# A change to a kernel

A Trainium2 kernel in Tile. Each change is traced through the code before it is run; then its result is given, and at the end why.

## The reference

~~~python
import numpy as np
def setup_inputs():
    B, N = 8, 2176
    return {
        "a": np.random.randn(B, N, N).astype(np.float32),
        "b": np.random.randn(B, N, N).astype(np.float32),
    }
def reference(a, b):
    prod = np.matmul(a, b)
    traces = np.diagonal(prod, axis1=1, axis2=2).sum(axis=-1)
    return traces.astype(np.float32)
import numpy as _np_drawn
_drawn = setup_inputs
def setup_inputs():
    _np_drawn.random.seed(228853995)
    return _drawn()
~~~

## The kernel

This version passes the check below.

~~~python
from contextlib import ExitStack
import concourse.bass as bass
import concourse.tile as tile
from concourse import mybir
from concourse._compat import with_exitstack
class Counted:
    def __init__(self, nc, name):
        self.sem, self.count = nc.alloc_semaphore(name), 0
    def by(self, ins, n=1):
        ins.then_inc(self.sem, n)
        self.count += n
        return self.count
@with_exitstack
def kernel_body(
    ctx: ExitStack,
    tc: tile.TileContext,
    a: bass.AP,
    b: bass.AP,
    out: bass.AP,
):
    nc = tc.nc
    P = 128
    BATCH, N, N2 = a.shape
    assert N == N2 and N % P == 0
    NT = N // P
    SIX, FIVE = 6, 5
    TWICE = 2 * SIX
    assert TWICE + FIVE == NT
    LAST = BATCH - 1
    bf16 = mybir.dt.bfloat16
    f32 = mybir.dt.float32
    MUL, ADD = mybir.AluOpType.mult, mybir.AluOpType.add
    SLOTS = 3
    HALF = 8 * P
    const = ctx.enter_context(tc.tile_pool(name="const", bufs=1))
    big = ctx.enter_context(tc.tile_pool(name="big", bufs=1))
    psum = ctx.enter_context(tc.tile_pool(name="psum", bufs=1, space=bass.MemoryType.PSUM))
    at = big.tile([P, NT, N], bf16, tag="at")
    a_six = big.tile([P, TWICE, N], bf16, tag="a_six")
    b_six = big.tile([P, TWICE, N], bf16, tag="b_six")
    five = big.tile([P, FIVE, N], bf16, tag="five")
    identity32 = const.tile([P, P], f32, tag="identity32")
    identity16 = const.tile([P, P], bf16, tag="identity16")
    ones = const.tile([P, 1], f32, tag="ones")
    sums = const.tile([P, 2 * LAST], f32, tag="sums")
    late = const.tile([P, 8], f32, tag="late")
    diagonal = const.tile([P, P], bf16, tag="diagonal")
    result = const.tile([P, BATCH], f32, tag="result")
    slots = [psum.tile([P, 8, P], f32, tag=f"aT{k}", name=f"aT{k}") for k in range(SLOTS)]
    trace_ps = psum.tile([P, P], f32, tag="trace")
    total = psum.tile([1, 2 * LAST + 1], f32, tag="total")
    groups = [(0, SIX), (SIX * P, SIX), (TWICE * P, FIVE)]
    def tiles_of(rows, start, m):
        words = rows.bitcast(f32)
        dst = at[:, :, start:start + P * m].rearrange("q v (p r) -> q v p r", r=m)
        pairs, singles = [], []
        for first, bm in groups:
            v = first // P
            if bm % 2 == 0:
                for t in range(bm // 2):
                    pairs.append((v + 2 * t, first // 2 + t, bm // 2))
            else:
                singles += [(v + r, first + r, bm) for r in range(bm)]
        for v, c0, step in pairs:
            yield (
                [(f32, r, words[:, r, c0:c0 + step * (P - 1) + 1:step]) for r in range(m)],
                dst[:, v:v + 2, :, :],
                lambda ps: ps[:, 0:m, :].bitcast(bf16).rearrange("q r (p s) -> q s p r", s=2),
            )
        each = 16 // m
        for at0 in range(0, len(singles), each):
            some = singles[at0:at0 + each]
            yield (
                [
                    (bf16, n * m + r, rows[:, r, c0:c0 + step * (P - 1) + 1:step])
                    for n, (_, c0, step) in enumerate(some) for r in range(m)
                ],
                dst[:, some[0][0]:some[0][0] + len(some), :, :],
                lambda ps, k=len(some): ps.bitcast(bf16).rearrange("q a b -> q (a b)")[
                    :, 0:k * m * P
                ].rearrange("q (n r p) -> q n p r", r=m, p=P),
            )
    six_tiles = [
        t for g in range(2)
        for t in tiles_of(a_six[:, g * SIX:(g + 1) * SIX, :], g * SIX * P, SIX)
    ]
    five_tiles = list(tiles_of(five, TWICE * P, FIVE))
    tiles = five_tiles + six_tiles
    EACH, HEAD = len(tiles), len(five_tiles)
    SECOND = HEAD + len(six_tiles) // 2
    on_vector = [n for n in range(EACH) if n % 4 == 3]
    on_scalar = [n for n in range(EACH) if n % 4 != 3]
    def flat(t):
        return t.rearrange("p r k -> p (r k)")
    def six(src):
        return src[0:TWICE * P, :].rearrange("(g p r) k -> p g (r k)", g=2, r=SIX)
    def rows_of(src, start, m, r0, r1):
        return src[start:start + P * m, :].rearrange("(p r) k -> p (r k)", r=m)[:, r0 * N:r1 * N]
    by_twos = "p (g r) k -> p g (r k)"
    def last_b(v):
        if v < TWICE:
            return b_six[:, v, :]
        return five[:, v - TWICE, :]
    class Piece:
        def __init__(self, v0, v1, lo=0, hi=N, parts=((0, P),)):
            self.v0, self.v1, self.lo, self.hi, self.parts = v0, v1, lo, hi, parts
            t, base = (b_six, 0) if v0 < TWICE else (five, TWICE)
            start, m = next((s, m) for s, m in groups if s <= v0 * P < s + m * P)
            r0, r1 = v0 - start // P, v1 - start // P
            assert r1 <= m and (v1 - v0 == 1 or (lo, hi) == (0, N))
            self.dst = flat(t[:, v0 - base:v1 - base, :])[:, lo:hi + (v1 - v0 - 1) * N]
            src = b[LAST, start:start + P * m, :].rearrange("(p r) k -> p (r k)", r=m)
            self.src = src[:, r0 * N + lo:(r1 - 1) * N + hi]
    pieces = [
        Piece(0, 6), Piece(6, 10), Piece(10, 12), Piece(12, 14), Piece(14, 15, parts=((0, 8), (8, 120), (120, P))),
        Piece(15, 16),
        Piece(16, 17, 6 * P, N), Piece(16, 17, 2 * P, 6 * P), Piece(16, 17, 0, 2 * P),
    ]
    shares = [
        (0, N, 0), (0, N, 0), (0, 0, 7), (0, 0, 6), (0, N, 0), (HALF, N, 2),
        (6 * P, 11 * P, 0), (0, 0, 0), (0, 0, 0),
    ]
    words, middle = flat(b_six[:, 0:2, :].bitcast(f32)), N // 2
    nc.scalar.dma_start(out=words, in_=rows_of(a[0], TWICE * P, FIVE, 0, 1))
    nc.scalar.copy(out=five[:, 0, :middle], in_=words[:, :middle])
    nc.vector.tensor_copy(out=five[:, 0, middle:], in_=words[:, middle:])
    with tc.tile_critical(no_gpsimd_drain=True) as section:
        def counted(name):
            return Counted(nc, name)
        d_a6, d_a5, d_b6, d_b5 = (counted(f"load_{x}") for x in ("a6", "a5", "b6", "b5"))
        d_half = [counted(f"half{g}") for g in range(2)]
        d_late = [counted(f"late{n}") for n in range(len(pieces))]
        zeros, ready = counted("zeros"), counted("ready")
        moved, made = nc.alloc_semaphore("moved"), nc.alloc_semaphore("made")
        free = [nc.alloc_semaphore(f"free{k}") for k in range(SLOTS)]
        scalar_done, vector_done = counted("scalar_done"), counted("vector_done")
        product, early, added = counted("product"), counted("early"), counted("added")
        parts, summed, resulted = counted("parts"), counted("summed"), counted("resulted")
        stored, idle = counted("stored"), nc.alloc_semaphore("idle")
        gp = nc.gpsimd
        arrivals = []
        def fetch(count, dst, src, opens=0):
            reached = count.by(gp.dma_start(out=dst, in_=src), 16)
            if opens:
                arrivals.append((count.sem, reached, opens))
        for n in range(BATCH):
            if n == 0:
                fetch(d_a5, flat(five[:, 1:FIVE, :]), rows_of(a[0], TWICE * P, FIVE, 1, FIVE), 1)
            else:
                gp.wait_ge(product.sem, 2 * n - 1)
                fetch(d_a5, flat(five), rows_of(a[n], TWICE * P, FIVE, 0, FIVE), 1)
                gp.wait_ge(made, EACH * n)
            if n < LAST:
                fetch(d_a6, a_six.rearrange(by_twos, g=2), six(a[n]), 2)
            else:
                for g in range(2):
                    fetch(
                        d_half[g], flat(a_six[:, g * SIX:(g + 1) * SIX, :]),
                        rows_of(a[n], g * SIX * P, SIX, 0, SIX), 1,
                    )
            if n == 0:
                tc.wait_critical_data_deps()
                gp.wait_ge(zeros.sem, 2)
                for t in (identity32, identity16):
                    ready.by(gp.affine_select(
                        out=t, in_=t, compare_op=mybir.AluOpType.not_equal, fill=1.0, base=0,
                        pattern=[[-1, P]], channel_multiplier=1,
                    ))
            if n < LAST:
                gp.wait_ge(made, EACH * n + HEAD)
                fetch(d_b5, flat(five), rows_of(b[n], TWICE * P, FIVE, 0, FIVE))
                if n:
                    gp.wait_ge(product.sem, 2 * n)
                fetch(d_b6, b_six.rearrange(by_twos, g=2), six(b[n]))
                continue
            gp.wait_ge(product.sem, 2 * n)
            for k, piece in enumerate(pieces):
                if piece.v0 == TWICE:
                    gp.wait_ge(made, EACH * n + HEAD)
                for p0, p1 in piece.parts:
                    fetch(d_late[k], piece.dst[p0:p1], piece.src[p0:p1])
        for _ in range(20):
            gp.sem_inc(idle)
        gp.drain()
        sp = nc.sync
        for sem, reached, opens in arrivals:
            sp.wait_ge(sem, reached)
            sp.sem_inc(moved, opens)
        pe = nc.tensor
        pe.wait_ge(ready.sem, 3)
        for k in range(SLOTS):
            pe.sem_inc(free[k])
        with pe.Fori(0, BATCH):
            for n, (moves, _, _) in enumerate(tiles):
                if n in (0, HEAD, SECOND):
                    pe.wait_ge(moved, 1).then_inc(moved, -1)
                ps = slots[n % SLOTS]
                pe.wait_ge(free[n % SLOTS], 1).then_inc(free[n % SLOTS], -1)
                for dtype, place, src in moves:
                    if dtype == f32:
                        last = pe.transpose(ps[:, place, :], src, identity32)
                    else:
                        ps16 = ps.bitcast(bf16).rearrange("q a b -> q (a b)")
                        last = pe.transpose(ps16[:, place * P:(place + 1) * P], src, identity16)
                last.then_inc(made, 1)
        pe.wait_ge(product.sem, 2 * LAST)
        early.by(pe.matmul(total[:, 0:2 * LAST], ones, sums, start=True, stop=True))
        pe.wait_ge(scalar_done.sem, BATCH)
        pe.wait_ge(vector_done.sem, BATCH)
        work = []
        for k, (piece, (lo, hi, more)) in enumerate(zip(pieces, shares)):
            mine = []
            for v in range(piece.v0, piece.v1):
                row = last_b(v)
                for c in range(piece.lo, piece.hi, P):
                    if not lo <= c < hi:
                        mine.append((k, at[:, v, c:c + P], row[:, c:c + P]))
            work += mine
            if more:
                x = at[:, piece.v1 - 1, :]
                work += [(k, x[:, 0:P], x[:, 0:4 * P])] * more
        waited, real = -1, [w for w in work if w[2].shape[-1] == P]
        for w in work:
            k, x, y = w
            if k != waited:
                pe.wait_ge(d_late[k].sem, d_late[k].count)
                waited = k
            if y.shape[-1] == P:
                ins = pe.matmul(trace_ps, x, y, start=w is real[0], stop=w is real[-1])
            else:
                pe.matmul(slots[0][:, 0:4, :], x, y, start=True, stop=True)
        added.by(ins)
        act = nc.scalar
        for n in range(BATCH):
            for t in on_scalar:
                _, dst, view = tiles[t]
                if t == on_scalar[0] and n:
                    act.wait_ge(product.sem, 2 * n)
                act.wait_ge(made, EACH * n + t + 1)
                ins = act.copy(out=dst, in_=view(slots[t % SLOTS]))
                if t != on_scalar[-1]:
                    ins.then_inc(free[t % SLOTS], 1)
                else:
                    scalar_done.by(ins)
        dve = nc.vector
        ready.by(dve.memset(ones, 1.0))
        for t in (identity32, identity16):
            zeros.by(dve.memset(t, 0.0))
        def multiply_reduce(x, y, acc, out=None):
            return dve.tensor_tensor_reduce(
                out=x if out is None else out, in0=x, in1=y, scale=1.0, scalar=0.0,
                op0=MUL, op1=ADD, accum_out=acc,
            )
        for n in range(BATCH):
            for t in on_vector:
                _, dst, view = tiles[t]
                if t == on_vector[0] and n:
                    dve.wait_ge(product.sem, 2 * n)
                dve.wait_ge(made, EACH * n + t + 1)
                ins = dve.tensor_copy(out=dst, in_=view(slots[t % SLOTS]))
                if t != on_vector[-1]:
                    ins.then_inc(free[t % SLOTS], 1)
                else:
                    vector_done.by(ins)
            dve.wait_ge(vector_done.sem, n + 1).then_inc(free[on_vector[-1] % SLOTS], 1)
            dve.wait_ge(scalar_done.sem, n + 1).then_inc(free[on_scalar[-1] % SLOTS], 1)
            if n == LAST:
                continue
            for k, (load, t, v0) in enumerate(((d_b5, five, TWICE), (d_b6, b_six, 0))):
                dve.wait_ge(load.sem, 16 * (n + 1))
                product.by(multiply_reduce(
                    flat(at[:, v0:v0 + t.shape[1], :]), flat(t), sums[:, 2 * n + k:2 * n + k + 1],
                ))
        dve.wait_ge(early.sem, 1)
        dve.reduce_sum(
            out=result[:1, 0:LAST],
            in_=total[:, 0:2 * LAST].rearrange("o (b n) -> o b n", n=2),
            axis=mybir.AxisListType.X,
        )
        cols = 0
        for k, (piece, (lo, hi, _)) in enumerate(zip(pieces, shares)):
            if hi > lo:
                dve.wait_ge(d_late[k].sem, d_late[k].count)
                t, base = (b_six, 0) if piece.v0 < TWICE else (five, TWICE)
                if piece.v1 - piece.v0 > 1:
                    x = flat(at[:, piece.v0:piece.v1, :])
                    y = flat(t[:, piece.v0 - base:piece.v1 - base, :])
                else:
                    x, y = at[:, piece.v0, lo:hi], last_b(piece.v0)[:, lo:hi]
                parts.by(multiply_reduce(x, y, late[:, cols:cols + 1]))
                cols += 1
        dve.wait_ge(added.sem, 1)
        parts.by(multiply_reduce(identity32, trace_ps, late[:, cols:cols + 1], out=diagonal))
        cols += 1
        for c in range(cols):
            pe.wait_ge(parts.sem, c + 1)
            ins = pe.matmul(
                total[:, 2 * LAST:], ones, late[:, c:c + 1], start=c == 0, stop=c == cols - 1,
            )
        summed.by(ins)
        dve.wait_ge(summed.sem, 1)
        resulted.by(dve.tensor_copy(out=result[:1, LAST:], in_=total[:, 2 * LAST:]))
        sp.wait_ge(resulted.sem, 1)
        stored.by(sp.dma_start(
            out=out.rearrange("(a b) -> a b", a=1), in_=result[:1, :],
        ), 16)
    landed = sp.to_reg(16)
    awaited = sp.wait_ge(stored.sem, landed).then_inc(stored.sem, 1)
    tc.add_manual_dep(
        awaited.ins, section.name,
        mybir.DependencyInfo(mybir.DependencyClass.NoSync, mybir.DependencyReason.DATA),
    )
_INS = ['a', 'b']
_OUTS = [((8,), 'float32')]
def kernel(**inputs):
    import numpy as _np
    import concourse.bacc as _bacc
    import concourse.tile as _tile
    from concourse import mybir as _mybir
    from concourse.bass_utils import run_bass_kernel_spmd as _run
    nc = _bacc.Bacc("TRN2", target_bir_lowering=False, num_devices=1)
    arrays, args = {}, []
    for name in _INS:
        a = _np.ascontiguousarray(inputs[name])
        if a.dtype.kind in "iu":
            a = a.astype(_np.int64)
        arrays[f"in_{name}_dram"] = a
        args.append(nc.dram_tensor(f"in_{name}_dram", a.shape, _mybir.dt.from_np(a.dtype), kind="ExternalInput").ap())
    for i, (shape, dtype) in enumerate(_OUTS):
        dt = _mybir.dt.from_np(_np.dtype(dtype))
        args.append(nc.dram_tensor(f"out_{i}_dram", shape, dt, kind="ExternalOutput").ap())
    with _tile.TileContext(nc) as tc:
        kernel_body(tc, *args)
    r = _run(nc, [arrays], core_ids=[0])
    got = tuple(r.results[0][f"out_{i}_dram"] for i in range(len(_OUTS)))
    return got[0]
~~~

## The check

Each version is built for the chip and then run in the instruction-level simulator with its race detector on. The run must end, and the outputs must be finite and agree with the reference within bounds. A version can fail by a data race, a semaphore race, a deadlock, NaN or inf, wrong values, a read of memory that it has not written, or a refusal by the build. The simulator fills memory that was never written with NaN and refuses most reads of bytes that still belong to an earlier tile. Tile gives a tile its slot at its first write; tiles of one tag take their slots in the order in which the code first writes them, while other ready work may be reordered; a deadlock over slots is found when the kernel is built.

## Change 1, to the kernel above

~~~diff
--- before.py
+++ after.py
@@ -48,6 +48,7 @@
     result = const.tile([P, BATCH], f32, tag="result")
     slots = [psum.tile([P, 8, P], f32, tag=f"aT{k}", name=f"aT{k}") for k in range(SLOTS)]
     trace_ps = psum.tile([P, P], f32, tag="trace")
+    near_ps = slots[1][:P // 2, 0, :P // 2]
     total = psum.tile([1, 2 * LAST + 1], f32, tag="total")
     groups = [(0, SIX), (SIX * P, SIX), (TWICE * P, FIVE)]
     def tiles_of(rows, start, m):
@@ -116,9 +117,10 @@
         Piece(15, 16),
         Piece(16, 17, 6 * P, N), Piece(16, 17, 2 * P, 6 * P), Piece(16, 17, 0, 2 * P),
     ]
+    NEAR = len(pieces) - 2
     shares = [
         (0, N, 0), (0, N, 0), (0, 0, 7), (0, 0, 6), (0, N, 0), (HALF, N, 2),
-        (6 * P, 11 * P, 0), (0, 0, 0), (0, 0, 0),
+        (7 * P, 11 * P, 0), (0, 0, 0), (0, 0, 0),
     ]
     words, middle = flat(b_six[:, 0:2, :].bitcast(f32)), N // 2
     nc.scalar.dma_start(out=words, in_=rows_of(a[0], TWICE * P, FIVE, 0, 1))
@@ -134,7 +136,8 @@
         moved, made = nc.alloc_semaphore("moved"), nc.alloc_semaphore("made")
         free = [nc.alloc_semaphore(f"free{k}") for k in range(SLOTS)]
         scalar_done, vector_done = counted("scalar_done"), counted("vector_done")
-        product, early, added = counted("product"), counted("early"), counted("added")
+        product, early = counted("product"), counted("early")
+        added = [counted(f"added{x}") for x in range(2)]
         parts, summed, resulted = counted("parts"), counted("summed"), counted("resulted")
         stored, idle = counted("stored"), nc.alloc_semaphore("idle")
         gp = nc.gpsimd
@@ -209,27 +212,33 @@
         pe.wait_ge(vector_done.sem, BATCH)
         work = []
         for k, (piece, (lo, hi, more)) in enumerate(zip(pieces, shares)):
-            mine = []
+            wide = P if k < NEAR else P // 2
             for v in range(piece.v0, piece.v1):
                 row = last_b(v)
-                for c in range(piece.lo, piece.hi, P):
+                for c in range(piece.lo, piece.hi, wide):
                     if not lo <= c < hi:
-                        mine.append((k, at[:, v, c:c + P], row[:, c:c + P]))
-            work += mine
+                        acc = trace_ps if k < NEAR else near_ps
+                        work.append((k, acc, at[:, v, c:c + wide], row[:, c:c + wide]))
             if more:
                 x = at[:, piece.v1 - 1, :]
-                work += [(k, x[:, 0:P], x[:, 0:4 * P])] * more
-        waited, real = -1, [w for w in work if w[2].shape[-1] == P]
+                work += [(k, None, x[:, 0:P], x[:, 0:4 * P])] * more
+        waited = -1
+        ends = [
+            (next(w for w in work if w[1] is acc), next(w for w in work[::-1] if w[1] is acc))
+            for acc in (trace_ps, near_ps)
+        ]
         for w in work:
-            k, x, y = w
+            k, acc, x, y = w
             if k != waited:
                 pe.wait_ge(d_late[k].sem, d_late[k].count)
                 waited = k
-            if y.shape[-1] == P:
-                ins = pe.matmul(trace_ps, x, y, start=w is real[0], stop=w is real[-1])
-            else:
+            if acc is None:
                 pe.matmul(slots[0][:, 0:4, :], x, y, start=True, stop=True)
-        added.by(ins)
+                continue
+            first, final = ends[k >= NEAR]
+            ins = pe.matmul(acc, x, y, start=w is first, stop=w is final)
+            if w is final:
+                added[k >= NEAR].by(ins)
         act = nc.scalar
         for n in range(BATCH):
             for t in on_scalar:
@@ -289,13 +298,20 @@
                     x, y = at[:, piece.v0, lo:hi], last_b(piece.v0)[:, lo:hi]
                 parts.by(multiply_reduce(x, y, late[:, cols:cols + 1]))
                 cols += 1
-        dve.wait_ge(added.sem, 1)
-        parts.by(multiply_reduce(identity32, trace_ps, late[:, cols:cols + 1], out=diagonal))
-        cols += 1
+        heights = [P] * cols
+        for done, acc in zip(added, (trace_ps, near_ps)):
+            h = acc.shape[0]
+            dve.wait_ge(done.sem, 1)
+            parts.by(multiply_reduce(
+                identity32[:h, :h], acc, late[:h, cols:cols + 1], out=diagonal[:h, :h],
+            ))
+            heights.append(h)
+            cols += 1
         for c in range(cols):
             pe.wait_ge(parts.sem, c + 1)
             ins = pe.matmul(
-                total[:, 2 * LAST:], ones, late[:, c:c + 1], start=c == 0, stop=c == cols - 1,
+                total[:, 2 * LAST:], ones[:heights[c]], late[:heights[c], c:c + 1],
+                start=c == 0, stop=c == cols - 1,
             )
         summed.by(ins)
         dve.wait_ge(summed.sem, 1)
~~~

### Trace

1. Hunks in order.
- `near_ps = slots[1][:P // 2, 0, :P // 2]`: a 64x64 f32 view of PSUM tile `aT1`.
- `NEAR = len(pieces) - 2` = 7. The share of piece 6 goes from `(6P, 11P)` to `(7P, 11P)`.
- `added` becomes two semaphores.
- Work tuples gain an accumulator. Pieces 7 and 8 use width 64 and `near_ps`. `ends` finds the first and last matmul of each accumulator.
- The DVE tail reduces both accumulators into `late` and `diagonal`. The last matmuls take `heights[c]` partitions.

2. PSUM space. Each slot is 8 x 128 x 4 = 4096 bytes, two banks, so three slots take six banks. `trace` and `total` take one each, eight in all. `near_ps` adds no tile. Its columns `0:64` at index 0 lie in the first bank of slot 1.

3. Who last uses slot 1? With m = 6 there are 3 + 3 pair tiles, and 5 singles at `each` = 2 give 3, so 9 tiles. With m = 5 there are 6 + 2 = 8. `EACH` = 26, `HEAD` = 8, `SECOND` = 17. Slot 1 holds tiles 1, 4, ..., 19, 22, 25. Tile 25 has 25 % 4 = 1, so it is the last ScalarE tile, and its copy does `scalar_done.by(ins)`. PE executes `pe.wait_ge(scalar_done.sem, BATCH)` before any work matmul, so the last read of slot 1 has completed. Tile 22 (ScalarE) and tile 19 (VectorE) signalled `free[1]`, which PE waited on before refilling the slot. The view is free when `near_ps` is first written.

4. Do the fillers touch that bank? They write `slots[0][:, 0:4, :]`, 512 f32, the first bank of slot 0. It is a different bank from `near_ps`.

5. Accumulation flags. Trace entries have k from 0 to 6 and near entries k = 7 and 8, so the groups run one after the other in different banks. `ends` uses object identity. Each real tuple is created once, and repeated tuples are fillers with `acc` None, skipped by `continue`. Near: k = 7 gives c = 256, 320, ..., 704, eight matmuls; k = 8 gives c = 0, 64, 128, 192, four. The first has `start`, the twelfth `stop`. By the Trainium skill's PSUM page, the start clears written bits for that bank and the quadrants written, here 0 and 1, and all twelve write the same 64x64. No stale sum remains.

6. Shapes and coverage. lhsT is `[128, 64]`, rhs `[128, 64]`, output `[64, 64]` from partition 0. The diagonal of each block holds the sums for columns c to c + 63. In row 16, PE takes 6P and 11P to 16P, VectorE takes 7P to 10P inclusive, and the near pieces take 0 to 6P. Every column occurs once. VectorE overwrites `at[:, 16, 7P:11P]` in place, and PE reads no column there. The fillers of k = 5 read `at[:, 15, 0:4P]`, while VectorE writes from 8P up.

7. Input arrival. PE waits on `d_late[k]` whenever k changes, so k = 7 and k = 8 each get their own wait on the full count of 16. `added[0]` rises on the last trace matmul (k = 6, c = 16P), and `added[1]` on the last near matmul. Each reaches 1 once, and VectorE waits for 1 on each. PE does not wait for VectorE's `parts` before finishing the near group, so no cycle appears.

8. Bank conflict. VectorE may read `trace_ps` while PE writes `near_ps`, but the banks differ. It reads `near_ps` only after `added[1]`, and PE then writes only `total`.

9. VectorE operands. `identity32[:64, :64]` is in SBUF and `near_ps` is the only PSUM input; `diagonal[:64, :64]` and `late[:64, 6:7]` are in SBUF. Shares with hi > lo are k = 0, 1, 4, 5, 6, so `cols` is 5, then columns 5 and 6 are added, 7 of 8 in `late`. `identity32` is never overwritten, because `out` is `diagonal`.

10. Is partition 64 to 127 of `late` column 6 read unwritten? `heights` is [128] x 5 + [128, 64], and the last matmul uses `ones[:64]` and `late[:64, 6:7]`. Only written bytes are read. PE waits for `parts` at 7, and VectorE makes exactly 7 increments. `start` is at c = 0 and `stop` at c = 6. The bank of `total` also holds the early sums, but `start` clears bits and not data, and the VectorE read of those sums precedes the first `parts` increment on its strict FIFO.

11. Does the second write of `diagonal` race with the first? Both reductions write `diagonal[:64, :64]`, and the wait between them is on `added[1]`, not `parts`. Both are VectorE instructions in one strict FIFO. The Trainium skill's VectorE page says that the next op does not start until the pipeline empties, and warns that this does not make a same-engine read-after-write safe. Here nothing reads `diagonal`, so only a write after a write remains, and its bytes do not reach the output. The passing code does put `dve.wait_ge(product.sem, 2 * n)` between its own overlapping writes of `at`, which leaves some chance that the detector demands such a wait. The Trainium skill does not say how write after write is judged.

12. Weighing. Bank, flags, coverage, counts and partition ranges all close. The riskiest new PSUM access is the first near matmul into slot 1, closed by `pe.wait_ge(scalar_done.sem, BATCH)`. The residual risk is the repeated write of `diagonal`, possible but not established. The forecast is a pass, with a data race as the alternative.

Verdict before the run: it passes the check (chance of passing: 66 in 100).

### Result

The version failed with a data race.

~~~text
RaceCondition: Single-core race (core 0)
WRITE(diagonal_73) without proper synchronization with prior op WRITE(diagonal_73) which is DVE instruction #92, but this WRITE is only synchronized with DVE instructions through #80.
Prior Instruction I-1056 : DVE TENSOR_TENSOR_REDUCE wait:S[added0]>=1 out=[dt.bfloat16@diagonal_73_set:[[128, 128], [1, 128]], dt.float32@late_72_set+5:[[8, 128], [1, 1]]] in=[dt.float32@identity32_68_set:[[128, 128], [1, 128]], dt.float32@trace_ps_78_set:[[128, 128], [1, 128]], 0, 1] isa_opcode=174 verify=True op_name=TENSOR_TENSOR_REDUCE rd1_en=True subdim=0 shape=CustomDveShape.TTSS imm2=0.0 row=1 perf_max=0 stateful=False 
Current Instruction I-1058 : DVE TENSOR_TENSOR_REDUCE wait:S[added1]>=1 out=[dt.bfloat16@diagonal_73_set:[[128, 64], [1, 64]], dt.float32@late_72_set+6:[[8, 64], [1, 1]]] in=[dt.float32@identity32_68_set:[[128, 64], [1, 64]], dt.float32@aT1_76_set:[[1024, 64], [1, 64]], 0, 1] isa_opcode=174 verify=True op_name=TENSOR_TENSOR_REDUCE rd1_en=True subdim=0 shape=CustomDveShape.TTSS imm2=0.0 row=1 perf_max=0 stateful=False 
~~~

## Why change 1 failed

Another version passed the same check. Against the failing version:

~~~diff
--- before.py
+++ after.py
@@ -44,7 +44,7 @@
     ones = const.tile([P, 1], f32, tag="ones")
     sums = const.tile([P, 2 * LAST], f32, tag="sums")
     late = const.tile([P, 8], f32, tag="late")
-    diagonal = const.tile([P, P], bf16, tag="diagonal")
+    diagonals = [const.tile([h, h], bf16, tag=f"diagonal{h}", name=f"diagonal{h}") for h in (P, P // 2)]
     result = const.tile([P, BATCH], f32, tag="result")
     slots = [psum.tile([P, 8, P], f32, tag=f"aT{k}", name=f"aT{k}") for k in range(SLOTS)]
     trace_ps = psum.tile([P, P], f32, tag="trace")
@@ -299,11 +299,11 @@
                 parts.by(multiply_reduce(x, y, late[:, cols:cols + 1]))
                 cols += 1
         heights = [P] * cols
-        for done, acc in zip(added, (trace_ps, near_ps)):
+        for done, acc, diagonal in zip(added, (trace_ps, near_ps), diagonals):
             h = acc.shape[0]
             dve.wait_ge(done.sem, 1)
             parts.by(multiply_reduce(
-                identity32[:h, :h], acc, late[:h, cols:cols + 1], out=diagonal[:h, :h],
+                identity32[:h, :h], acc, late[:h, cols:cols + 1], out=diagonal,
             ))
             heights.append(h)
             cols += 1
~~~

The message names both writes: I-1056, waiting on `added0`, writes all 128 columns of `diagonal`, and I-1058, waiting on `added1`, writes its 64x64 corner. Both come from `out=diagonal[:h, :h]` inside `for done, acc in zip(added, (trace_ps, near_ps))`. Between them stands only `dve.wait_ge(done.sem, 1)`. For the second trip that is PE's increment on the last `near_ps` matmul, and PE reaches it without waiting for the first reduction. The first reduction increments `parts`, but VectorE never waits on `parts`. So the first write is instruction #92 while the known order ends at #80, likely the last copy covered by PE's `pe.wait_ge(vector_done.sem, BATCH)`.

The deciding rule comes from the message: a second VectorE write over the same bytes needs a completion wait or an explicit drain, and queue order is not enough.

In the repair, `diagonals` holds two tiles with separate tags, and the loop gives each trip its own through `out=diagonal`. The overlap is gone, which cures the fault. The passing kernel had a single reduction into `diagonal`, so nothing overlapped.

No instruction reads `diagonal`, and the sums go to separate `late` columns. By the code, either landing order leaves the result unchanged, so this pair is only the checker's objection (not run on a chip).

The trace in hindsight. Step 11 found the exact pair and went wrong in judging it: "Both are VectorE instructions in one strict FIFO... so only a write after a write remains". It assumed that dead bytes and queue order would satisfy a race check that looks at accesses, not at their use. It cited the warning that the pipeline drain does not make a same-engine read-after-write safe, then left write after write open.

The printed code gave the evidence: `dve.wait_ge(product.sem, 2 * n)` stands before copies overwrite `at`, while no wait on `parts` stands between the two reductions. Step 12 then weighed an unordered overlap that occurs on every schedule as residual risk and forecast a pass.

The other counts hold: 26 tiles, tile 25 last on ScalarE in slot 1, 8 + 4 near matmuls, five vector shares and seven `parts` increments. The bank, coverage and partition checks also stand.

To carry over. When a change makes one VectorE reduction run twice, check its discarded elementwise `out` as well as its accumulator. If both trips write the same scratch bytes and neither a wait nor an explicit drain between them implies the first has completed, this checker reports a race even though nothing reads the scratch.
